# A change to a kernel

A Trainium2 kernel in Tile. Each change is traced through the code before it is run; then its result is given, and at the end why.

## The inputs

From the reference program:

~~~python
D_MODEL = 1024
BATCH = 1
SEQ = 512
DEPTH = 1
CHUNK = 64
Q_BLOCK = 128
D_A = D_MODEL // 2
N_A = 64
H_A = D_A // N_A
LORA_W = max(32, int(round(1.8 * D_A ** 0.5 / 32)) * 32)
LORA_A = max(32, int(round(1.8 * D_A ** 0.5 / 32)) * 32)
LORA_G = max(32, int(round(0.6 * D_A ** 0.8 / 32)) * 32)
LNX_EPS = 64e-5
D_B = D_MODEL // 2
HD_B = 64
H_B = D_B // HD_B
D_FF = ((8 * D_MODEL // 3 + 255) // 256) * 256
RMS_EPS = 1e-6
SHIFT_COLS = 3 * D_A + LORA_W + LORA_A + LORA_G
FOX_COLS = 3 * D_B + H_B
IN_COLS = SHIFT_COLS + FOX_COLS + 2 * D_MODEL
kernel_name = "rwkv7_fox_gated_macaron_block"
_drawn_inputs = setup_inputs
def setup_inputs(seed: int = 0) -> dict:
    key = jax.random.key(seed)
    ks = jax.random.split(key, 28)
    L = DEPTH
    f32 = jnp.float32
    def nrm(k, shape, scale):
        return jax.random.normal(k, shape, f32) * scale
    def gain(k, shape):
        return 1.0 + 0.05 * jax.random.normal(k, shape, f32)
    return {
        "x": nrm(ks[0], (BATCH, SEQ, D_MODEL), 1.0),
        "ffn1_norm": gain(ks[1], (L, D_MODEL)),
        "ffn1_w1": nrm(ks[2], (L, D_MODEL, D_FF), D_MODEL ** -0.5),
        "ffn1_w3": nrm(ks[3], (L, D_MODEL, D_FF), D_MODEL ** -0.5),
        "ffn1_w2": nrm(ks[4], (L, D_FF, D_MODEL), D_FF ** -0.5),
        "mix_norm": gain(ks[5], (L, D_MODEL)),
        "w_in": nrm(ks[6], (L, D_MODEL, IN_COLS), D_MODEL ** -0.5),
        "shift_mu": jax.random.uniform(ks[7], (L, SHIFT_COLS), f32),
        "rwkv_w0": jax.random.uniform(ks[8], (L, D_A), f32, -6.5, -1.5),
        "rwkv_w_up": nrm(ks[9], (L, LORA_W, D_A), 0.5 * LORA_W ** -0.5),
        "rwkv_a0": nrm(ks[10], (L, D_A), 0.1),
        "rwkv_a_up": nrm(ks[11], (L, LORA_A, D_A), LORA_A ** -0.5),
        "rwkv_g_up": nrm(ks[12], (L, LORA_G, D_A), LORA_G ** -0.5),
        "rwkv_k_k": 0.85 + 0.05 * jax.random.normal(ks[13], (L, D_A), f32),
        "rwkv_k_a": gain(ks[14], (L, D_A)),
        "rwkv_r_k": nrm(ks[15], (L, H_A, N_A), 0.1),
        "rwkv_lnx_g": gain(ks[16], (L, D_A)),
        "rwkv_lnx_b": nrm(ks[17], (L, D_A), 0.02),
        "rwkv_proj": nrm(ks[18], (L, D_A, D_MODEL), D_A ** -0.5),
        "fox_f_bias": 2.0 + 0.5 * jax.random.normal(ks[19], (L, H_B), f32),
        "fox_q_norm": gain(ks[20], (L, HD_B)),
        "fox_k_norm": gain(ks[21], (L, HD_B)),
        "fox_proj": nrm(ks[22], (L, D_B, D_MODEL), D_B ** -0.5),
        "w_out": nrm(ks[23], (L, D_MODEL, D_MODEL), D_MODEL ** -0.5),
        "ffn2_norm": gain(ks[24], (L, D_MODEL)),
        "ffn2_w1": nrm(ks[25], (L, D_MODEL, D_FF), D_MODEL ** -0.5),
        "ffn2_w3": nrm(ks[26], (L, D_MODEL, D_FF), D_MODEL ** -0.5),
        "ffn2_w2": nrm(ks[27], (L, D_FF, D_MODEL), D_FF ** -0.5),
        "final_norm": gain(jax.random.fold_in(key, 99), (D_MODEL,)),
    }
def setup_inputs(seed=0):
    import zlib
    import numpy as np
    out = dict(_drawn_inputs(seed))
    spreads = {}
    factors = {'rwkv_w_up': 8.0,
     'rwkv_a0': 5.371,
     'rwkv_k_k': 4.188,
     'rwkv_k_a': 3.855,
     'rwkv_lnx_g': 4.191,
     'rwkv_lnx_b': 8.0,
     'fox_q_norm': 7.86,
     'fox_k_norm': 8.0,
     'ffn2_norm': 3.047}
    for name, (base, spread) in spreads.items():
        noise = np.random.default_rng([zlib.crc32(name.encode()), seed]).standard_normal(out[name].shape)
        drawn = base * np.exp(spread * noise) if base else spread * noise
        out[name] = __import__('jax').numpy.asarray(drawn.astype(out[name].dtype))
    for name, factor in factors.items():
        out[name] = (out[name] * factor).astype(out[name].dtype)
    return out
~~~

## The kernel

This version passes the check below. Parts that the changes do not touch are left out, as marked.

~~~python
import math
from contextlib import ExitStack
import concourse.bass as bass
import concourse.tile as tile
from concourse import mybir
from concourse.masks import make_identity
from concourse._compat import with_exitstack
F32 = mybir.dt.float32
F32R = mybir.dt.float32r
BF16 = mybir.dt.bfloat16
AF = mybir.ActivationFunctionType
ALU = mybir.AluOpType
AX = mybir.AxisListType
PSUM = bass.MemoryType.PSUM
DRAM = bass.MemoryType.DRAM
P = 128
T = 512
D = 1024
KD = D // P
# ... lines 20 to 22 left out
NP = DA // P
C = 32
NC = T // C
# ... lines 26 to 32 left out
PAR_Q, PAR_K, PAR_F = 66, 67, 68
PAR_N = 69
PAD = 32
COL_W = 3 * DA
COL_G = COL_W + 64
COL_Q = COL_W + 160
COL_KF = COL_Q + 512
# ... lines 40 to 50 left out
):
    nc = tc.nc
    dve, act, pool, pe = nc.vector, nc.scalar, nc.gpsimd, nc.tensor
    cp = ctx.enter_context(tc.tile_pool(name="cp", bufs=1))
    xp = ctx.enter_context(tc.tile_pool(name="xp", bufs=1))
    wp = ctx.enter_context(tc.tile_pool(name="wp", bufs=2))
    tp = ctx.enter_context(tc.tile_pool(name="tp", bufs=4))
    pm = ctx.enter_context(tc.tile_pool(name="pm", bufs=2, space=PSUM))
    pr = ctx.enter_context(tc.tile_pool(name="pr", bufs=3, space=PSUM))
    pf = ctx.enter_context(tc.tile_pool(name="pf", bufs=3, space=PSUM))
    dp = ctx.enter_context(tc.tile_pool(name="dp", bufs=1, space=DRAM))
    def bank(name, pool_=None):
        pool_ = pool_ or pm
        return pool_.tile([P, T], F32, tag="b", name=name)
    def tmp(name, shape=(P, T), dt=F32, tag="t", **kw):
        return tp.tile(list(shape), dt, tag=tag, name=name, **kw)
    ident = cp.tile([P, P], F32, name="ident")
# ... lines 68 to 83 left out
    epsr = cp.tile([P, 1], F32, name="epsr")
# ... lines 85 to 90 left out
    sel = cp.tile([P, 8], F32, name="sel")
    def load_raw(aps, kt, n, raw=None, keep=False):
        if raw is None:
            raw = wp.tile([P, kt, n], F32, tag="raw", name="raw", bufs=4)
        for c0, src in aps:
            got = nc.sync.dma_start(raw[:, :, c0:c0 + src.shape[1]],
                                    src.rearrange("(k p) c -> p k c", p=P))
            if keep:
                tc.keep_in_program_order(got)
        return raw
    def split_w(raw, kt, n, eng=None, own=None):
        if own is None:
            hi = wp.tile([P, kt, n], F32R, tag="whi", name="whi", bufs=2)
            lo = wp.tile([P, kt, n], F32R, tag="wlo", name="wlo", bufs=2)
        elif isinstance(own, int):
            hi, lo = [xp.tile([P, kt, n], F32R, tag=f"x{i}{own}", name=f"own{i}{own}") for i in "hl"]
        else:
            hi, lo = own
        act.copy(hi[:], raw[:])
        (eng or dve).tensor_tensor(lo[:], raw[:], hi[:].bitcast(F32), op=ALU.subtract)
        return hi, lo
    def load_w(aps, kt, n, eng=None, own=None, keep=False):
        return split_w(load_raw(aps, kt, n, keep=keep), kt, n, eng, own)
    def mm3(ps, whi, wlo, xhi, xlo, first, last, keep=False):
# ... lines 115 to 130 left out
        for i, part in enumerate(parts):
# ... lines 132 to 146 left out
    class Norm:
        def __init__(s, gain):
            s.hi, s.lo, s.gain, s.n = [None] * KD, [None] * KD, gain, 0
            s.acc = None
            s.rstd = None
        def scale(s, c, eng=None):
# ... lines 153 to 162 left out
        def square(s, c, eng=None):
            if s.n == 0:
                s.acc = xp.tile([P, T], F32, tag="acc", name="acc", bufs=2)
                act.activation(s.acc[:], xT[c][:], AF.Square)
            else:
                sq = tmp("sq")
                act.activation(sq[:], xT[c][:], AF.Square)
                if s.n < KD - 1:
                    s.tail = (eng or pool).tensor_tensor(s.acc[:], s.acc[:], sq[:], op=ALU.add)
                else:
                    s.last = sq
            s.n += 1
# ... lines 175 to 183 left out
        def root(s):
            ln = tmp("rln")
            ln_act(ln[:], s.ps[:], bias=epsr[:, 0:1], scale=1.0 / D)
            s.rstd = xp.tile([P, T], F32, tag="rstd", name="rstd")
# ... lines 188 to 192 left out
        def cols(s, ps, whi, wlo, m, holes=(), ks=range(KD)):
# ... lines 194 to 200 left out
    def pc(i):
        return par[:, i:i + 1]
# ... lines 203 to 205 left out
    for _ in range(8):
# ... lines 207 to 211 left out
    with tc.tile_pool(name="x0", bufs=1) as x0:
        keep = tc.keep_in_program_order
# ... lines 214 to 229 left out
        def copy(c):
            keep(act.copy(xT[c][:], xtps[c][:]))
        def part(c, lo, eng=dve):
# ... lines 233 to 252 left out
        for _ in range(4):
# ... lines 254 to 314 left out
        for k in range(4, KD):
            for n in range(3):
                done = product(1, k, n)
        first.append([i.ins for i in (hi3, lo3, done)])
# ... lines 319 to 328 left out
    def f32(ap):
        return ap.bitcast(F32)
# ... lines 331 to 376 left out
    class Seven:
        def __init__(s, nrm, w1, w3, hp, store, place, own, area, both, half, mid, out):
            s.nrm, s.w, s.hp, s.store, s.place = nrm, (w1, w3), hp, store, place
            s.area, s.mid, s.out = area, mid, out
            s.S = area[:, 0:4 * T].rearrange("p (b n) -> p b n", n=T)
            s.bh, s.bl = [both[:, i * 2 * T:(i + 1) * 2 * T] for i in range(2)]
            s.dh, s.dl = [half[:, i * T:(i + 1) * T] for i in range(2)]
            s.tags = [f"e{j}" for j in range(2 * own)] + [f"h{i}{j}" for j in range(KF - 8 + own, KF) for i in "hl"]
            s.E = [[], [], [], []]
            s.ready = {}
            s.carry = [[], [], []]
# ... lines 388 to 427 left out
        def run(s, j, kind, nxt):
# ... lines 429 to 432 left out
            new = {}
# ... lines 434 to 478 left out
            rstd = s.nrm.rstd
# ... lines 480 to 485 left out
            if kind == "S":
# ... lines 487 to 508 left out
                ws = [s.flat(ah, 0, 4), s.bh[:, 0:T], s.bh[:, T:2 * T], s.flat(ah, 4, 8), s.flat(ch, 0, 4), s.dh, s.flat(ch, 4, 8)]
# ... lines 510 to 565 left out
        def last(s):
# ... lines 567 to 569 left out
    keep = tc.keep_in_program_order
    def ffn(nrm, w1, w3, w2, nxt, during=(), first=None, final=None, seven=None):
        with tc.tile_pool(name="hp", bufs=1) as hp:
            hh, hl, done = [], [], []
# ... lines 574 to 576 left out
            def place_h(j):
                got = []
                for i in "hl":
                    n = 2 * (j - 10) + (i == "l")
                    pool_, tag = (rtp, f"{seven['stream']}{n}") if 0 <= n < KD else (hp, f"h{i}{j}")
                    got.append(pool_.tile([P, T], F32R, name=f"h{i}{j}", tag=tag))
# ... lines 583 to 610 left out
            for j in range(KF):
                c0 = j * P
# ... lines 613 to 625 left out
                else:
# ... lines 627 to 630 left out
                    for ps, w, ready in ((pa, w1, got[0]), (pb, w3, got[1])):
                        with ExitStack() as order:
                            for i in behind if early else ():
                                order.enter_context(tc.issue_after(i))
                            mms = nrm.cols(ps[:], *(ready or load_w([(0, w[0][:, c0:c0 + P])], KD, P)), P, gates)
                        if early and w is w1:
                            with tc.issue_after(mms[-1].ins):
# ... lines 638 to 646 left out
                if j in during:
                    with tc.issue_after(pin.ins):
                        during[j]()
                done.append((j, pa, pb))
                if nrm.rstd is not None:
                    evacuate()
                for n in range(2):
                    if sv and j == seven["sums"][n]:
                        with ExitStack() as order:
                            for i in sv.end if first else ():
                                order.enter_context(tc.issue_after(i.ins))
# ... lines 658 to 663 left out
            for m in range(KD - (final is not None)):
                ps = bank("pd")
                for k0, kn in cuts:
                    wh, wl = load_w([(0, w2[0][k0 * P:(k0 + kn) * P, m * P:(m + 1) * P])], kn, P)
# ... lines 668 to 670 left out
                if sv:
                    o = tmp("fo")
                    dve.tensor_tensor(o[:], ps[:], nrm.rstd[:], op=ALU.mult)
                dve.scalar_tensor_tensor(xT[m][:], o[:], 0.5, xT[m][:], op0=ALU.mult, op1=ALU.add)
                nxt(m)
            if final is not None:
                m = KD - 1
                quarters = [(k0, min(4, KF - k0)) for k0 in range(0, KF, 4)]
                ws = [load_w([(0, w2[0][k0 * P:(k0 + kn) * P, m * P:(m + 1) * P])], kn, P, own=i)
                      for i, (k0, kn) in enumerate(quarters)]
                for h in range(2):
                    ps = bank("pd")
                    cols = slice(h * T // 2, (h + 1) * T // 2)
                    for (k0, kn), (wh, wl) in zip(quarters, ws):
# ... lines 685 to 688 left out
                    if sv:
                        o = tmp("fo")[:, 0:T // 2]
                        dve.tensor_tensor(o, ps[:, 0:T // 2], nrm.rstd[:, cols], op=ALU.mult)
                    dve.scalar_tensor_tensor(xT[m][:, cols], o, 0.5, xT[m][:, cols], op0=ALU.mult, op1=ALU.add)
                    final(h)
    mix = Norm(PAR_MIX)
    xsave = dp.tile([KD, P, T], F32, name="xsave")
    def mix_add(c):
        nc.gpsimd.dma_start(xsave[c], xT[c][:])
        mix.add(c)
    def early_places(hp):
        return (hp.tile([P, 4 * T], F32, name="wsum")[:], hp.tile([P, 4 * T], F32R, name="wtwo")[:],
                hp.tile([P, D], F32R, name="wone")[:], xp.tile([P, T], F32, name="mid", tag="acc", bufs=2)[:], tmp("gate")[:])
# ... lines 702 to 704 left out
    def win(c0, n=P):
        return [(0, W[:, c0:c0 + n])]
    nrm2 = Norm(PAR_FFN2)
    with ExitStack() as mx:
        rp = mx.enter_context(tc.tile_pool(name="rp", bufs=1))
        sctx = ExitStack()
        sp = sctx.enter_context(tc.tile_pool(name="sp", bufs=1))
        G = [[sp.tile([P, NC, 2, C], F32, name=f"G{p}{q}", tag=f"G{p}{q}") for q in range(2)] for p in range(NP)]
        BKs = [sp.tile([P, NC, 2, C], F32, name=f"BK{p}", tag=f"BK{p}") for p in range(NP)]
# ... lines 714 to 718 left out
        Tall = sp.tile([P, 2 * C * C], F32, name="Tall", tag="Tall")
        nka = rp.tile([P, NP], F32, name="nka")
        dve.tensor_scalar(nka[:], par[:, PAR_KA:PAR_KA + NP], -1.0, None, op0=ALU.mult)
        tiny = rp.tile([P, PAD], F32, name="tiny")
# ... lines 723 to 726 left out
        PC = rp.tile([P, NP, NC], F32, name="PC")
        def shifted(o, src, rows, mu):
            act.activation(o[0:rows, :], src[0:rows, :], AF.Copy, scale=omu[0:rows, mu - PAR_MU:mu - PAR_MU + 1])
            dve.scalar_tensor_tensor(o[0:rows, 1:T], src[0:rows, 0:T - 1], pc(mu)[0:rows, :], o[0:rows, 1:T],
                                     op0=ALU.mult, op1=ALU.add)
        mix.gather()
        psa, psg = bank("pl"), bank("pl")
        mms = mix.cols(psa[0:72, :], *load_w([(0, W[:, COL_W:COL_W + 64]), (64, W[:, COL_F:COL_F + 8])], KD, 72), 72)
        wg = load_w(win(COL_G, 96), KD, 96)
        with tc.issue_after(mms[-1].ins):
            mms = mix.cols(psg[0:96, :], *wg, 96, ks=range(2))
        with tc.issue_after(mms[-1].ins):
            total = mix.sums()
        with tc.issue_after(total.ins):
            mix.cols(psg[0:96, :], *wg, 96, ks=range(2, KD))
        mix.root()
        tc.keep_in_program_order(act.preload_act_table_set("sigmoid_and_others"))
        rc = rp.tile([P, NB], F32, name="rc")
        rps = bank("rct", pr)
        for b in range(NB):
            pe.transpose(rps[:, b * P:(b + 1) * P], mix.rstd[:, b * P:(b + 1) * P], ident[:])
        dve.tensor_copy(rc[:], rps[:, 0:T:P])
        la = rp.tile([P, T], F32, name="la", tag="la")
        lg = tmp("lg")
        lgsave = dp.tile([96, T], F32, name="lgsave")
        fz = la
        def normed(ps, rows=P):
            u = tmp("u")
            dve.tensor_tensor(u[0:rows, :], ps[0:rows, :], mix.rstd[0:rows, :], op=ALU.mult)
            return u
        u = normed(psa, 72)
        shifted(la, u, 64, PAR_MUA)
        dve.tensor_scalar(fz[64:72, :], u[64:72, :], pc(PAR_F)[64:72, :], None, op0=ALU.add)
        u = normed(psg, 96)
        shifted(lg, u, 96, PAR_MUG)
        act.activation(la[0:32, :], la[0:32, :], AF.Tanh)
# ... lines 763 to 765 left out
        act.copy(lw[q0], la[q0, :])
        act.copy(lw[q2], la[q0, :])
        dve.tensor_tensor(lw[q1], la[q0, :], f32(lw[q0]), op=ALU.subtract)
        act.copy(lx[q1], la[q1, :])
        act.copy(lx[q0], la[q1, :])
        dve.tensor_tensor(lx[q2], la[q1, :], f32(lx[q1]), op=ALU.subtract)
# ... lines 772 to 774 left out
        for p in range(NP):
            za.append((zslots[2 * p], zslots[2 * p + 1]))
            for i, (w_, x_, par0, o) in enumerate(((uw, lw, PAR_W0, zslots[2 * p]), (ux, lx, PAR_A0, zslots[2 * p + 1]))):
                ps = bank("pz", (pr, pf)[i])
                pe.matmul(ps[:], w_[0:96, p * P:(p + 1) * P], x_[0:96, :], start=True, stop=True)
                tc.keep_in_program_order(act.activation(o, ps[:], AF.Sigmoid, bias=pc(par0 + p)))
# ... lines 781 to 784 left out
        t2 = pctx.enter_context(tc.tile_pool(name="t2", bufs=1, side="right"))
        cmask = t2.tile([P, T], F32, name="cmask")
        pool.memset(cmask[:], 1.0)
        pool.memset(cmask[:].rearrange("p (c t) -> p c t", t=C)[:, :, 0:1], 0.0)
        Ld = dp.tile([P, C, C], F32, name="Ld")
        Td = dp.tile([P, C, C], F32, name="Td")
# ... lines 791 to 793 left out
        ch = lambda t: t[:].rearrange("p (c t) -> p c t", t=C)
        alt = {"Pi": Tall[:, 0:T], "kk": Tall[:, T:2 * T], "Pp": Tall[:, 2 * T:2 * T + NC * (C + 1)]}
        def prep(name, p, n=T):
            if p % 2 == 0:
                return alt[name]
            t = t2.tile([P, n], F32, name=name, tag=name)
            return t[:]
        def work(name, dt=F32):
            late = name in ("kka", "rk", "bon")
            return t2.tile([P, T], dt, name=name, tag="sb" if late else "sa", bufs=3 if late else 5)
        def column(c0, p, o, mu):
            ps = bank("pk")
            mms = mix.cols(ps[:], *load_w(win(c0 + p * P), KD, P), P)
            u = t2.tile([P, T], F32, name="u", tag="u", bufs=3)
            dve.tensor_tensor(u[:], ps[:], mix.rstd[:], op=ALU.mult)
# ... lines 809 to 811 left out
        def plain_gate(m):
            ps = bank("pgt")
            mms = mix.cols(ps[:], *load_w(win(COL_GA + m * P), KD, P), P)
            g = xp.tile([P, T], F32, tag="acc", name="gs", bufs=2)
            if m < NP:
                dve.tensor_tensor(g[:], ps[:], mix.rstd[:], op=ALU.mult)
            else:
                act.copy(g[:], ps[:])
            nc.gpsimd.dma_start(gsave[m], g[:])
            return mms
        def step(p):
            if p % 3 == 0:
                k, r = spare[2], spare[3]
            else:
                k, r = [t2.tile([P, T], F32, name=f"{n}{p}")[:] for n in "kr"]
# ... lines 827 to 831 left out
            act.activation(kk[:], k[:], AF.Copy, scale=pc(PAR_KK + p))
            sq = work("ksq")
            act.activation(sq[:], kk[:], AF.Square)
            hi, lo = work("khi", F32R), work("klo", F32R)
            split(hi[:], lo[:], sq[:])
            t = work("kt")
            act.activation(t[:], a[:], AF.Identity, bias=nka[:, p:p + 1], scale=pc(PAR_KA + p))
            dve.scalar_tensor_tensor(k[:], t[:], 1.0, k[:], op0=ALU.add, op1=ALU.mult)
            dve.tensor_tensor_scan(cz[:], cmask[:], cz[:], initial=0.0, op0=ALU.mult, op1=ALU.add)
            Pp = prep("Pp", p, NC * (C + 1)).rearrange("p (c t) -> p c t", t=C + 1)
            pool.memset(Pp[:, :, 0:1], 1.0)
            Pi = prep("Pi", p)
            with tc.issue_after(logs.ins):
                act.activation(Pi[:], cz[:], AF.Exp, scale=DEC)
                act.activation(Pp[:, :, 1:C + 1], ch(cz), AF.Exp, scale=-DEC)
            pool.tensor_copy(PC[:, p, :], Pp[:, :, C])
            dve.tensor_tensor(BK[:, :, 1, :], ch(k), ch(Pi), op=ALU.mult)
            mms = column(0, p, r, 0)
            ps = bank("pn", pf)
            with tc.issue_after(mms[2].ins):
                pe.matmul(ps[:], bonesr[:], hi[:], start=True, stop=False)
                pe.matmul(ps[:], bonesr[:], lo[:], start=False, stop=True)
            rn = work("krn")
            act.activation(rn[:], ps[:], AF.Relu, bias=tiny[:, 1:2])
            with tc.issue_after(logs.ins):
                act.activation(rn[:], rn[:], AF.Ln, bias=tiny[:, 0:1])
            act.activation(rn[:], rn[:], AF.Exp, scale=-0.5)
            dve.tensor_tensor(kk[:], kk[:], rn[:], op=ALU.mult)
# ... lines 860 to 862 left out
            for q in range(2):
                s = slice(q * 64, (q + 1) * 64)
                dve.scalar_tensor_tensor(G[p][q][s, :, 0, :], ch(kk)[s], -1.0, Pp[s, :, 0:C],
                                         op0=ALU.mult, op1=ALU.mult)
            for q in range(2):
                s = slice(q * 64, (q + 1) * 64)
                dve.tensor_tensor(G[p][q][s, :, 1, :], ch(r)[s], Pp[s, :, 1:C + 1], op=ALU.mult)
            column(2 * DA, p, v, 8)
            mms = plain_gate(p)
            gps = [pr.tile([P, 8, 2, C], F32, tag="b", name="gp") for _ in range(2)]
            for a_ in range(2):
                with tc.issue_after(mms[5].ins):
# ... lines 875 to 881 left out
                for q in range(2):
                    g = (a_ + q) % 2
                    o = slice((1 - q) * 64, (2 - q) * 64)
                    dve.tensor_tensor(
                        G[p][q][o, g * 8:(g + 1) * 8].rearrange("p c a t -> p c (a t)"),
                        gps[g][o].rearrange("p c a t -> p c (a t)"),
                        gmask[o].rearrange("p a t -> p (a t)").unsqueeze(1).broadcast_to([64, 8, 2 * C]),
                        op=ALU.mult)
            for q in range(2):
                r0 = (1 - q) * 64
                un = (q * NP + p) * NC
                nc.gpsimd.dma_start(Ld[un:un + NC].rearrange("c s t -> s c t"), G[p][q][r0:r0 + C, :, 0, :])
                pool.memset(G[p][q][r0:r0 + C, :, 0, :], 0.0)
            rk = work("rk")
            dve.scalar_tensor_tensor(rk[:], r[:], pc(PAR_RK + p), k[:], op0=ALU.mult, op1=ALU.mult)
            ps = bank("pn", pr)
            hi, lo = work("rhi", F32R), work("rlo", F32R)
            split(hi[:], lo[:], rk[:])
            with tc.issue_after(gm.ins):
# ... lines 901 to 904 left out
            act.activation(bon[:], bon[:], AF.Identity, bias=pc(PAR_LB + p))
# ... lines 906 to 909 left out
        t2 = fctx.enter_context(tc.tile_pool(name="fx", bufs=1, side="right"))
        Lu = Ls[:].rearrange("p a b -> p (a b)").rearrange("p (s t) -> p s t", t=C)
        nc.gpsimd.dma_start(Lu, Ld[:])
        pool.memset(Tall[:], 0.0)
        TT = t2.tile([P, 2 * T], F32, tag="pt", name="TT")
        pool.memset(TT[:], 0.0)
        pool.memset(TT[:, 0:C * C:C + 1], 1.0)
        TT = TT[:].rearrange("p (a b) -> p a b", b=C)
        prod = t2.tile([P, C * C // 4], F32, name="prod", tag="tr", bufs=2)
        for t in range(C - 1):
            n, m = t + 1, C - 1 - t
            pv = prod[:, 0:n * m].rearrange("p (a b) -> p a b", b=m)
            dve.tensor_tensor(pv, TT[:, 0:n, t:t + 1].broadcast_to([P, n, m]),
                              Lu[:, t, n:C].unsqueeze(1).broadcast_to([P, n, m]), op=ALU.mult)
            inv = dve.tensor_tensor(TT[:, 0:n, n:C], TT[:, 0:n, n:C], pv, op=ALU.add)
        tw = nc.scalar.dma_start(Td[:], TT)
        Tb = Tall[:].rearrange("p (a c t) -> p a c t", a=2, c=NC)
        tv = Td[:].rearrange("(q i u) s t -> q i s u t", q=2, i=2)
        for i in range(2):
            for q in range(2):
                o = i * 64 + q * C
                (nc.scalar, nc.gpsimd)[q].dma_start(
                    Tb[o:o + C].rearrange("p a c t -> p (a c) t")[:, :, q * C:(q + 1) * C], tv[q, i])
        def heads():
            return [(p, q) for p in range(NP) for q in range(2)]
        def half(q):
            return slice(q * 64, (q + 1) * 64)
        def load_qk(p):
            both = []
            for c0, par0 in ((COL_Q, PAR_Q), (COL_KF, PAR_K)):
                o = t2.tile([P, T], F32, name=f"qk{c0}{p}", tag=f"qk{c0}{p}")
                ps = bank("pq")
                mix.cols(ps[:], *load_w(win(c0 + p * P), KD, P), P)
                act.copy(o[:], ps[:])
                both.append((o, par0))
            qks[p] = both
        def square_of(p, n):
            o = qks[p][n][0]
            if p < NP // 2:
                dve.tensor_tensor(o[:], o[:], mix.rstd[:], op=ALU.mult)
            sq = tmp("qsq")
            act.activation(sq[:], o[:], AF.Square)
            return halved(sq[:])
        def head_sum(p, n, part):
# ... lines 954 to 966 stand in the diff
        vps = [bank(f"pv{b}", q_) for b, q_ in zip(range(NB), (pm, pm, pf, pf))]
        for kg, (wh, wl) in enumerate(vw):
            for b in range(NB):
                bs = slice(b * P, (b + 1) * P)
                for k in range(2):
                    kk = kg * 2 + k
                    mm3(vps[b][:], mix.hi[kk][:, bs], mix.lo[kk][:, bs], wh[:, k, :], wl[:, k, :],
                        kk == 0, kk == KD - 1)
        for b in range(NB):
            o = vts[b]
            act.activation(o[:], vps[b][:], AF.Copy, scale=rc[:, b:b + 1])
            vt.append(o)
        plain_gate(NP)
        plain_gate(NP + 1)
        load_qk(0)
        load_qk(1)
        ahead = plain_gate(NP + 2)[-1]
        klc = [t2.tile([P, T], F32R, name=f"klc{q}", tag=f"klc{q}") for q in range(2)]
        def forget():
            FR = slice(64, 72)
            nf = tmp("nf", (72, T))
            act.activation(nf[FR, :], fz[FR, :], AF.Abs)
            act.activation(nf[FR, :], nf[FR, :], AF.Exp, scale=-1.0)
            act.activation(nf[FR, :], nf[FR, :], AF.Ln, bias=onec[FR, 0:1])
            dve.scalar_tensor_tensor(nf[FR, :], fz[FR, :], 0.0, nf[FR, :], op0=ALU.min, op1=ALU.subtract)
            dve.tensor_tensor_scan(fz[FR, :], ones[FR, 0:1].broadcast_to([8, T]), nf[FR, :], initial=0.0, op0=ALU.mult, op1=ALU.subtract)
            for q in range(2):
                o = (1 - q) * 64
                pool.memset(f32(klc[q][:]), 0.0)
                dve.tensor_copy(klc[q][o:o + 8, :], fz[FR, :])
            for q in range(2):
                o = (1 - q) * 64
                dve.tensor_tensor(klc[q][o + 32:o + 40, :], fz[FR, :], f32(klc[0][FR, :]), op=ALU.subtract)
        with tc.issue_after(inv.ins):
            first_part = square_of(0, 0)
            forget()
        RD = [sp.tile([P, 2, NP, 2, 64], F32, name=f"RD{i}", tag=f"RD{i}") for i in range(4)]
        Rs, Ds = [RD[i // 2][:, i % 2] for i in range(4)], [RD[2 + i // 2][:, i % 2] for i in range(4)]
        for q in range(2):
            pool.memset(Rs[0][half(q), :, q, :], 0.0)
            for i in range(4):
                o = (1 - q) * 64
                pool.memset(Rs[i][o:o + 32, :, q, :], 0.0)
# ... lines 1010 to 1015 stand in the diff
                keep(pe.transpose(vp[0:64, p].rearrange("p a b -> p (a b)"), vs[p][:, c * C:(c + 2) * C], ident[:]))
            bp = pr.tile([P, NP, 2, 64], F32, tag="b", name="bp")
# ... lines 1018 to 1048 stand in the diff
                s.at = {b: sum(c + 1 for c in s.bl[:j]) * P for j, b in enumerate(s.bl)}
                s.w = sum(b + 1 for b in s.bl) * P
            def logits(s):
                qa, kb, mx_ = pairs[s.p]
                s.lps = []
                for q in range(2):
                    lp = pf.tile([P, T], F32, tag="b", name="lp")
                    s.lps.append(lp)
                    for b in s.bl:
                        n, bs = (b + 1) * P, slice(b * P, (b + 1) * P)
                        l = lp[:, s.at[b]:s.at[b] + n]
                        keep(pe.matmul(l, qa[q][:, bs], kb[q][:, 0:n], start=True, stop=False))
                        keep(pe.matmul(l, qb[q][:, bs], klc[q][:, 0:n], start=False, stop=False))
                        keep(pe.matmul(l[:, b * P:n], identb[:], dmask[:], start=False, stop=True))
            def weights(s):
                for q in range(2):
                    pt, mx = pts[:, q], pairs[s.p][2][q]
                    for b in s.bl:
                        n, mb = (b + 1) * P, mx[:, b:b + 1]
# ... lines 1068 to 1087 stand in the diff
                    for k in range(b + 1):
                        o = s.at[b] + k * P
                        for q in range(2):
# ... lines 1091 to 1133 stand in the diff
            n = min(n, left[0])
# ... lines 1135 to 1147 stand in the diff
            xps = pr.tile([P, 2, 64], F32, tag="b", name="xps")
            for p, q in heads():
                o = (p // 2) * 64 + q * C
                keep(pe.matmul(xps[o:o + C, p % 2, :], G[p][q][:, c, 0, :], R[:, p, q, :], start=True, stop=True,
                               tile_position=(0, o)))
            Xs = sp.tile([P, 2, 64], F32, tag="Xs", name="Xs", bufs=2)
            dve.tensor_copy(Xs[:], xps[:])
            return Xs
# ... lines 1156 to 1163 stand in the diff
            R, Rn, Dt = Rs[c % 4], Rs[(c + 1) % 4], Ds[c % 4]
# ... lines 1165 to 1192 stand in the diff
                    keep(pe.matmul(sps[half(q), p, :], Dt[:, p, q, :], R[:, p, q, :], start=True, stop=True))
                for q in range(2):
                    decay = dve.tensor_tensor(Rn[half(q), :, q, :], sps[half(q)],
                                              PC[half(q), :, c:c + 1].broadcast_to([64, NP, 64]), op=ALU.mult)
# ... lines 1197 to 1210 stand in the diff
            wh, wl = w
            ps = bank("ppj")
            for k in range(NP):
                for n, (a, b) in enumerate(((wh, 0), (wh, 1), (wl, 0))):
                    keep(pe.matmul(ps[:], a[:, k, :], y[k][b], start=k == 0 and n == 0, stop=k == NP - 1 and n == 2))
            return ps
        def halves(tiles):
            return [t[:, i * 8:(i + 1) * 8].rearrange("p c a t -> p (c a t)") for t in tiles for i in range(2)]
        with tc.issue_after(qks["tanh"].ins):
            logs = act.preload_act_table_set("natural_log_exp_and_others")
        gslot = halves([g for gg in G for g in gg])
        tslot = [Tall[:, i * T:(i + 1) * T] for i in range(4)]
        ya = [duo(f"BK{p}", f"ya{p}", F32R) for p in range(NP)]
        ya = [[t[:, i] for i in range(2)] for t in ya]
        gup = gslot[10]
        nc.sync.dma_start(gup[0:96, :], rwkv_g_up[0])
        lg = gslot[11]
        nc.sync.dma_start(lg[0:96, :], lgsave[:])
        bons = gslot[12:16]
        for p in range(NP):
            nc.sync.dma_start(bons[p], bsave[p])
        parts = [[t2.tile([P, T], F32R, tag=f"{n}{q}", name=f"y{n}{q}")[:] for q in range(2)] for n in ("qa", "kb", "klc")]
        parts.append([rp.tile([P, T], F32R, tag="la", name="yla")[:], t2.tile([P, T], F32R, tag="qb1", name="yqb")[:]])
        for p in range(NP):
            split(*parts[p], vs[p])
        ybs = []
        for p in range(NP):
            o = vtp.tile([P, T], F32R, name=f"yh{p}", tag=f"vt{p}")
            l = t2.tile([P, T], F32R, name=f"yl{p}", tag=f"qk{COL_KF}{p}")
            split(o[:], l[:], yb[p][:])
            ybs.append((o[:], l[:]))
        def fox(m):
            g = gslot[m]
# ... lines 1244 to 1247 left out
        def centred(p, pool_):
            yc = bank("yc", pool_)
            for i in range(2):
                keep(pe.matmul(yc[:], center[:], parts[p][i], start=i == 0, stop=i == 1))
            ycs.append(yc)
        def squared(p):
            sq = gslot[8 + p % 2]
            act.activation(sq, ycs[p][:], AF.Square)
            sums.append(halved(sq))
        def summing(p):
            ps = bank("pg", pf)
            for i in range(2):
                keep(pe.matmul(ps[:], bonesr[:], sums[p][i][:], start=i == 0, stop=i == 1))
            rn = tslot[p]
            with tc.issue_after(logs.ins):
                act.activation(rn, ps[:], AF.Ln, bias=epsl[:, 0:1], scale=1.0 / 64)
                act.activation(rn, rn, AF.Exp, scale=-0.5)
        def normed_y(p):
            y = vs[p]
            dve.tensor_tensor(y, ycs[p][:], tslot[p], op=ALU.mult)
            dve.scalar_tensor_tensor(y, y, pc(PAR_LG + p), bons[p], op0=ALU.mult, op1=ALU.add)
            ps = bank("pg", pf)
# ... lines 1270 to 1273 left out
        for p in range(NP):
            centred(p, pr if p < 3 else pf)
# ... lines 1276 to 1288 left out
        def ahead_of(m):
            with tc.issue_after(squares.ins):
                rw.append(proj_w(m, rwkv_proj, own=m))
# ... lines 1292 to 1297 left out
        parted = normed_y(3)
# ... lines 1299 to 1304 left out
        slot = [h[:, i] for h in [duo(f"RD{p}", f"ga{p}") for p in range(NP)] for i in range(2)]
        for m in range(KD):
            nc.gpsimd.dma_start(slot[m], gsave[m])
            if NP <= m < NP + 3:
                dve.tensor_tensor(slot[m], slot[m], mix.rstd[:], op=ALU.mult)
        def late_tanh(m, behind):
            if m < NP + 3:
                with tc.issue_after(behind.ins):
                    act.activation(slot[m], slot[m], AF.Tanh, scale=0.5)
        for m in range(3):
            late_tanh(m, parted)
        rtp = ctx.enter_context(tc.tile_pool(name="xr2", bufs=1, side="right"))
# ... lines 1317 to 1323 left out
        for m in range(KD):
# ... lines 1325 to 1328 left out
            ms.append((mh[m], ml[m]))
            late_tanh(m + 3, split(*ms[m], g))
        for m in range(KD):
            wh, wl = load_w([(0, w_out[0][:, m * P:(m + 1) * P])], KD, P)
            ps = bank("pw")
# ... lines 1334 to 1338 left out
    fp = ctx.enter_context(tc.tile_pool(name="fin", bufs=1, side="right"))
# ... lines 1340 to 1344 left out
    def after():
        fin["fg"] = fp.tile([P, D], F32, name="fg", tag="fg")
        nc.gpsimd.dma_start(fin["fg"][:], final_norm.unsqueeze(0).broadcast_to([P, D]))
        fin["O"] = [fp.tile([P, NB, D // 2], F32, name=f"O{i}", tag=f"O{i}") for i in range(2)]
        fin["acc"] = fp.tile([P, T], F32, name="facc", tag="facc")
        fin["sq7"] = fp.tile([P, T], F32, name="sq7", tag="sq7")
        fin["fr"] = fp.tile([P, 44], F32, name="fr", tag="fr")
    def tokens(m, b0, nb):
        ps = pr.tile([P, nb, P], F32, tag="b", name="ot")
        for b in range(nb):
            pe.transpose(ps[:, b, :], xT[m][:, (b0 + b) * P:(b0 + b + 1) * P], ident[:])
        ms_ = slice(m * P, (m + 1) * P)
        dve.tensor_tensor(fin["O"][m // 4][:, b0:b0 + nb, m % 4 * P:(m % 4 + 1) * P], ps[:], fin["fg"][:, ms_].unsqueeze(1).broadcast_to([P, nb, P]), op=ALU.mult)
    def almost(m):
        if m == 0:
            tc.keep_in_program_order(act.preload_act_table_set("natural_log_exp_and_others"))
            act.activation(fin["acc"][:], xT[m][:], AF.Square)
        else:
            sq = tmp("osq")
            act.activation(sq[:], xT[m][:], AF.Square)
            pool.tensor_tensor(fin["acc"][:], fin["acc"][:], sq[:], op=ALU.add)
        tokens(m, 0, NB)
    def final(h):
        m, b0 = KD - 1, 2 * h
        hs = slice(b0 * P, (b0 + 2) * P)
        act.activation(fin["sq7"][:, hs], xT[m][:, hs], AF.Square)
        ps = bank("os", pf)
        for b in (b0, b0 + 1):
            for t, st in ((fin["acc"], True), (fin["sq7"], False)):
                pe.matmul(ps[:, b:b + 1], t[:, b * P:(b + 1) * P], ones[:, 0:1], start=st, stop=not st)
        tokens(m, b0, 2)
        r = fin["fr"][:, b0:b0 + 2]
        act.activation(r, ps[:, b0:b0 + 2], AF.Ln, bias=epsr[:, 0:1], scale=1.0 / D)
        act.activation(r, r, AF.Exp, scale=-0.5)
        for b, c, e in ((b0, 0, dve), (b0 + 1, 1, act), (b0, 1, dve), (b0 + 1, 0, dve)):
            o = fin["O"][c][:, b]
            if e is act:
                act.activation(o, o, AF.Copy, scale=fin["fr"][:, b:b + 1])
# ... lines 1383 to 1391 left out
def kernel(**inputs):
# ... lines 1393 to 1397 left out
    for name in _INS:
        a = np.ascontiguousarray(inputs[name])
        arrays[f"in_{name}_dram"] = a
        args.append(nc.dram_tensor(f"in_{name}_dram", a.shape, mybir.dt.from_np(a.dtype), kind="ExternalInput").ap())
# ... lines 1402 to 1406 left out
~~~

## The check

Each version is built for the chip and then run in the instruction-level simulator with its race detector on. The run must end, and the outputs must be finite and agree with the reference within bounds. A version can fail by a data race, a semaphore race, a deadlock, NaN or inf, wrong values, a read of memory that it has not written, or a refusal by the build. The simulator fills memory that was never written with NaN and refuses most reads of bytes that still belong to an earlier tile. Tile gives a tile its slot at its first write; tiles of one tag take their slots in the order in which the code first writes them, while other ready work may be reordered; a deadlock over slots is found when the kernel is built.

## Change 1, to the kernel above

~~~diff
--- before.py
+++ after.py
@@ -954,13 +954,17 @@
             ps = bank("pq2")
             for i in range(2):
                 keep(pe.matmul(ps[:], bonesr[:], part[i][:], start=i == 0, stop=i == 1))
-            o, par0 = qks[p][n]
-            rn = tmp("qrn")
-            act.activation(rn[:], ps[:], AF.Ln, bias=epsr[:, 0:1], scale=1.0 / 64)
-            qks["last"] = act.activation(rn[:], rn[:], AF.Exp, scale=-0.5)
-            dve.scalar_tensor_tensor(o[:], o[:], pc(par0), rn[:], op0=ALU.mult, op1=ALU.mult)
-            qks[p][n] = o
-            qks["normed"] = qks.get("normed", 0) + 1
+            def rooted():
+                o, par0 = qks[p][n]
+                rn = tmp("qrn")
+                act.activation(rn[:], ps[:], AF.Ln, bias=epsr[:, 0:1], scale=1.0 / 64)
+                qks["last"] = act.activation(rn[:], rn[:], AF.Exp, scale=-0.5)
+                qks["normed"] = qks.get("normed", 0) + 1
+                def scaled():
+                    dve.scalar_tensor_tensor(o[:], o[:], pc(par0), rn[:], op0=ALU.mult, op1=ALU.mult)
+                    qks[p][n] = o
+                side.insert(0, (0.7, scaled))
+            return rooted
         qks = {}
         vw = [load_w([(0, W[k0 * P:(k0 + 2) * P, COL_VF:COL_VF + 512])], 2, 512, dve) for k0 in range(0, KD, 2)]
         vt = []
@@ -1010,6 +1014,12 @@
                 pool.tensor_copy(Ds[i][half(q), :, q, :],
                                  ident[half(q), half(q)].unsqueeze(1).broadcast_to([64, NP, 64]))
         keep = tc.keep_in_program_order
+        class Kept:
+            def __init__(s, eng):
+                s.eng = eng
+            def __getattr__(s, name):
+                f = getattr(s.eng, name)
+                return lambda *a, **k: keep(f(*a, **k))
         def stage(c, keep=keep):
             vp = pr.tile([P, NP, 2, 64], F32, tag="b", name="vp")
             for p in range(NP):
@@ -1018,31 +1028,48 @@
             for p in range(NP):
                 keep(pe.transpose(bp[:, p].rearrange("p a b -> p (a b)"),
                                   BKs[p][:, c:c + 2].rearrange("p c a b -> p (c a b)"), ident[:]))
+            return vp, bp
+        def stage_v(c, vp):
             for j in range(2):
-                Rj, Dj = Rs[(c + j) % 4], Ds[(c + j) % 4]
                 for q in range(2):
                     o = 32 + (1 - q) * 64
-                    act.copy(Rj[o:o + 32, :, q, :], vp[j * C:(j + 1) * C, :, q, :])
-                    act.copy(Dj[half(1 - q), :, q, :], bp[half(j), :, q, :])
+                    act.copy(Rs[(c + j) % 4][o:o + 32, :, q, :], vp[j * C:(j + 1) * C, :, q, :])
+        def stage_b(c, bp):
+            for j in range(2):
+                for q in range(2):
+                    act.copy(Ds[(c + j) % 4][half(1 - q), :, q, :], bp[half(j), :, q, :])
         pts = t2.tile([P, 2, T], F32, tag="pt", name="pts")
         qb = [rp.tile([P, T], F32R, name="qb0", tag="la"), t2.tile([P, T], F32R, name="qb1", tag="qb1")]
         yb, pairs = [], {}
+        side = []
+        def flush(budget):
+            while side and budget > 0:
+                cost, do = side.pop(0)
+                do()
+                budget -= cost
         def operands(p):
-            qp, kp = qks[p]
             qa = [t2.tile([P, T], F32R, tag=f"qa{q}", name=f"qa{q}") for q in range(2)]
             kb = [t2.tile([P, T], F32R, tag=f"kb{q}", name=f"kb{q}") for q in range(2)]
-            for q in range(2):
-                h_, g_ = half(q), half(1 - q)
-                h = 2 * p + q
+            mx_ = [tp.tile([P, PAD], F32, tag=f"mx{q}", name=f"mx{q}", bufs=2) for q in range(2)]
+            pairs[p] = qa, kb, mx_
+            def high(q):
+                qp, h_ = qks[p][0], half(q)
                 act.copy(qa[q][h_, :], qp[h_, :])
-                dve.tensor_tensor(qa[q][g_, :], qp[h_, :], f32(qa[q][h_, :]), op=ALU.subtract)
+                act.copy(qb[q][h_, :], qp[h_, :])
+            def keys(q):
+                kp, h_, g_ = qks[p][1], half(q), half(1 - q)
                 dve.tensor_copy(kb[q][h_, :], kp[h_, :])
                 dve.tensor_copy(kb[q][g_, :], kp[h_, :])
+            def low(q):
+                qp, h_, g_ = qks[p][0], half(q), half(1 - q)
+                dve.tensor_tensor(qa[q][g_, :], qp[h_, :], f32(qa[q][h_, :]), op=ALU.subtract)
+                dve.tensor_copy(qb[q][g_, :], sel[g_, 2 * p + q:2 * p + q + 1].broadcast_to([64, T]))
+            def low_keys(q):
+                kp, h_ = qks[p][1], half(q)
                 dve.tensor_tensor(klc[q][h_, :], kp[h_, :], f32(kb[q][h_, :]), op=ALU.subtract)
-                act.copy(qb[q][h_, :], qp[h_, :])
-                dve.tensor_copy(qb[q][g_, :], sel[g_, h:h + 1].broadcast_to([64, T]))
-            mx_ = [tp.tile([P, PAD], F32, tag=f"mx{q}", name=f"mx{q}", bufs=2) for q in range(2)]
-            pairs[p] = qa, kb, mx_
+            for do, cost in ((high, 0.1), (keys, 0.9), (low, 1.1), (low_keys, 0.7)):
+                for q in range(2):
+                    side.append((cost, lambda do=do, q=q: do(q)))
         class Unit:
             def __init__(s, p, i):
                 s.p, s.i, s.bl = p, i, ((0, 1), (2,), (3,))[i]
@@ -1068,20 +1095,22 @@
                         l = s.lps[q][:, s.at[b]:s.at[b] + n]
                         dve.tensor_reduce(mb, l, axis=AX.X, op=ALU.max, negate=True)
                         act.activation(pt[:, s.at[b]:s.at[b] + n], l, AF.Exp, bias=mb, accum_out=mx[:, NB + b:NB + b + 1])
+            def scaled(s):
+                for q in range(2):
+                    pt, mx = pts[:, q], pairs[s.p][2][q]
                     sb_ = mx[:, NB + s.bl[0]:NB + s.bl[-1] + 1]
                     dve.reciprocal(sb_, sb_)
                     for b in s.bl:
                         v = pt[:, s.at[b]:s.at[b] + (b + 1) * P]
                         dve.tensor_scalar(v, v, mx[:, NB + b:NB + b + 1], None, op0=ALU.mult)
             def turned(s):
-                s.trs = []
                 for q in range(2):
-                    tpp = s.lps[q]
                     for k in range(s.w // P):
-                        keep(pe.transpose(tpp[:, k * P:(k + 1) * P], pts[:, q, k * P:(k + 1) * P], ident[:]))
-                    tr = t2.tile([P, T], F32, tag="tr", name="tr", bufs=2)
-                    act.copy(tr[:, 0:s.w], tpp[:, 0:s.w])
-                    s.trs.append(tr)
+                        keep(pe.transpose(s.lps[q][:, k * P:(k + 1) * P], pts[:, q, k * P:(k + 1) * P], ident[:]))
+            def copied(s):
+                s.trs = [t2.tile([P, T], F32, tag="tr", name="tr", bufs=2) for q in range(2)]
+                for q in range(2):
+                    act.copy(s.trs[q][:, 0:s.w], s.lps[q][:, 0:s.w])
             def values(s):
                 av, qp = s.lps[1], qks[s.p][0]
                 for j, b in enumerate(s.bl):
@@ -1091,43 +1120,49 @@
                             h = 2 * s.p + q
                             keep(pe.matmul(av[half(q), j * P:(j + 1) * P], vt[k][:, h * 64:(h + 1) * 64],
                                            s.trs[q][:, o:o + P], start=k == 0, stop=k == b))
+            def done(s):
+                av, qp = s.lps[1], qks[s.p][0]
                 dve.tensor_copy(qp[:, s.bl[0] * P:(s.bl[-1] + 1) * P], av[:, 0:len(s.bl) * P])
                 if s.i == 2:
                     yb.append(qp)
         units = [Unit(p, i) for p in range(NP) for i in range(3)]
         to_norm, parted, late = [], [], []
         tasks = [("qk", p, n) for p in (2, 3) for n in range(2)] + [("gate", n + NP + 3, 0) for n in range(9)]
-        def task_w(t):
+        def raw_of(t):
             c0 = (COL_Q, COL_KF)[t[2]] + t[1] * P if t[0] == "qk" else COL_GA + t[1] * P
-            return load_w(win(c0), KD, P)
+            return load_raw(win(c0), KD, P)
+        raws = [raw_of(t) for t in tasks[0:3]]
+        ws = [split_w(raws.pop(0), KD, P)]
         def tanhs():
             while late and qks["normed"] == 2 * NP:
                 m, g = late.pop(0)
-                with tc.issue_after(qks["last"].ins):
-                    qks["tanh"] = act.activation(g[:], g[:], AF.Tanh, scale=0.5)
+                qks["tanh"] = act.activation(g[:], g[:], AF.Tanh, scale=0.5)
                 nc.sync.dma_start(gsave[m], g[:])
         def wide():
-            w = task_w(tasks[0])
             for n, t in enumerate(tasks):
-                nw = task_w(tasks[n + 1]) if n + 1 < len(tasks) else None
+                w = ws.pop(0)
+                if n + 3 < len(tasks):
+                    raws.append(raw_of(tasks[n + 3]))
+                if n + 1 < len(tasks):
+                    side.insert(0, (1.25, lambda: ws.append(split_w(raws.pop(0), KD, P))))
                 ps = bank("pq" if t[0] == "qk" else "pgt")
                 for k in range(KD):
                     mm3(ps[:], w[0][:, k, :], w[1][:, k, :], mix.hi[k][:], mix.lo[k][:], k == 0, k == KD - 1, True)
                     if k < KD - 1:
                         yield
-                w = nw
-                if t[0] == "qk":
-                    o = t2.tile([P, T], F32, name=f"qk{t[2]}{t[1]}", tag=f"qk{(COL_Q, COL_KF)[t[2]]}{t[1]}")
-                    dve.tensor_tensor(o[:], ps[:], mix.rstd[:], op=ALU.mult)
-                    qks.setdefault(t[1], []).append((o, (PAR_Q, PAR_K)[t[2]]))
-                    to_norm.append(t[1:])
-                else:
-                    g = xp.tile([P, T], F32, tag="acc", name="gs", bufs=2)
-                    dve.tensor_tensor(g[:], ps[:], mix.rstd[:], op=ALU.mult)
-                    late.append((t[1], g))
-                    tanhs()
+                def evacuated(t=t, ps=ps):
+                    if t[0] == "qk":
+                        o = t2.tile([P, T], F32, name=f"qk{t[2]}{t[1]}", tag=f"qk{(COL_Q, COL_KF)[t[2]]}{t[1]}")
+                        dve.tensor_tensor(o[:], ps[:], mix.rstd[:], op=ALU.mult)
+                        qks.setdefault(t[1], []).append((o, (PAR_Q, PAR_K)[t[2]]))
+                        to_norm.append(t[1:])
+                    else:
+                        g = xp.tile([P, T], F32, tag="acc", name="gs", bufs=2)
+                        dve.tensor_tensor(g[:], ps[:], mix.rstd[:], op=ALU.mult)
+                        late.append((t[1], g))
+                        tanhs()
+                side.insert(0, (0.7, evacuated))
                 yield
-        stage(0, lambda i: i)
         products = wide()
         left = [KD * len(tasks)]
         def some(n):
@@ -1135,13 +1170,17 @@
             left[0] -= n
             for _ in range(n):
                 next(products)
-        def head_sums():
-            if parted:
-                head_sum(*parted.pop())
-            if to_norm:
+        def square():
+            if to_norm and not parted:
                 t = to_norm.pop(0)
                 parted.append((*t, square_of(*t)))
-            tanhs()
+        def head_sums():
+            if not parted:
+                return None
+            return head_sum(*parted.pop())
+        v0, b0 = stage(0, lambda i: i)
+        stage_v(0, v0)
+        stage_b(0, b0)
         some_of = [(3, 1, 3)] * 16
         def read(c):
             R = Rs[c % 4]
@@ -1156,8 +1195,9 @@
         places = (1, 2, 3, 5, 6, 7, 9, 10, 11, 12, 13, 14)
         def unit(n):
             return units[places.index(n)] if n in places else None
+        dve, act = Kept(nc.vector), Kept(nc.scalar)
         parted.append((0, 0, first_part))
-        to_norm.append((0, 1))
+        to_norm.extend([(0, 1), (1, 0), (1, 1)])
         with tc.issue_after(ahead.ins):
             Xs = read(0)
         for c in range(NC):
@@ -1165,28 +1205,41 @@
             cs = slice(c * C, (c + 1) * C)
             u, v = unit(c - 1), unit(c)
             n = some_of[c]
-            if c % 2 == 0 and c + 2 < NC:
-                stage(c + 2)
+            if c in (1, 4, 8, 12):
+                operands((1, 4, 8, 12).index(c))
+            new = c % 2 == 0 and c + 2 < NC
+            if new:
+                vp, bp = stage(c + 2)
+            flush(3)
+            square()
             some(n[0])
+            if new:
+                stage_v(c + 2, vp)
             if u:
                 u.turned()
             else:
-                head_sums()
+                ends = head_sums()
             ups = pr.tile([P, 2, 64], F32, tag="b", name="ups")
             for p in range(NP):
                 h = half(p // 2)
                 keep(pe.matmul(ups[h, p % 2, :], Tb[h, p % 2, c, :], Xs[h, p % 2, :], start=True, stop=True))
+            if u:
+                u.copied()
             for i in range(2):
                 act.copy(R[64:96, 2 * i:2 * i + 2, 0, :], ups[64 * i:64 * i + 32])
                 act.copy(R[0:32, 2 * i:2 * i + 2, 1, :], ups[64 * i + 32:64 * i + 64])
             some(n[1])
-            if c in (1, 4, 8, 12):
-                operands((1, 4, 8, 12).index(c))
+            if not u and ends:
+                ends()
+                square()
+            flush(1.4)
             if v:
                 v.logits()
                 v.weights()
             some(n[2])
-            head_sums()
+            if new:
+                stage_b(c + 2, bp)
+            ends = head_sums()
             if c + 1 < NC:
                 sps = pr.tile([P, NP, 64], F32, tag="b", name="sps")
                 for p, q in heads():
@@ -1197,14 +1250,20 @@
             yps = pr.tile([P, NP, C], F32, tag="b", name="yps")
             for p, q in heads():
                 keep(pe.matmul(yps[half(q), p, :], R[:, p, q, :], G[p][q][:, c, 1, :], start=True, stop=True))
+            if v:
+                v.scaled()
             act.copy(V4[:, :, cs], yps[:])
             if u:
                 u.values()
+            if ends:
+                ends()
             if c + 1 < NC:
                 Xs = read(c + 1)
-            if c == 0:
-                with tc.issue_after(decay.ins):
-                    to_norm.extend([(1, 0), (1, 1)])
+            if u:
+                u.done()
+            tanhs()
+        flush(1000)
+        dve, act = nc.vector, nc.scalar
         def proj_w(m, wt, own=None):
             return load_w([(0, wt[0][:, m * P:(m + 1) * P])], NP, P, own=own, keep=wt is rwkv_proj or m > 3)
         def proj(w, y):
~~~

### Trace

1. The diff, hunk by hunk.
 - `head_sum`: the Ln/Exp and the DVE scaling move into closures `rooted` and `scaled`; `scaled` is put at the front of `side`. Buffers: PSUM `pq2`, tmp `qrn`, `qks`.
 - `Kept` is added; `stage` now returns `vp, bp`, and its copies move to `stage_v` and `stage_b` (pool `pr`).
 - `side` and `flush(budget)` are added; `operands` queues its pieces (`qa`, `kb`, `qb`, `klc`) on `side`.
 - `Unit` is split into `weights`, `scaled`, `turned`, `copied`, `values`, `done` (pool `pf`, tags `pt`, `tr`).
 - `wide`: raw loads run three tasks ahead (tag `raw`, 4 slots), the weight split is put on `side`, and the evacuation of `ps` is put on `side`.
 - `head_sums` is split into `square` and a part that returns `rooted`.
 - Main loop: `dve` and `act` become `Kept`; `flush(3)` and `flush(1.4)` run in each trip; the two `operands` and staging positions move; the `to_norm` list starts with three entries.

2. `Kept` first. `dve, act = Kept(nc.vector), Kept(nc.scalar)` rebinds locals of the kernel function, and the closures (`scaled`, `evacuated`, `split_w`) look these names up when called. Every DVE and ACT instruction of the loop therefore goes through `keep`, which is `tc.keep_in_program_order`. The PE matmuls of the loop, `mm3(..., True)` included, are kept as well. So each of the three engines has its order fixed as the code issues it. Whether `keep` returns the instruction that `qks["tanh"].ins` needs is not printed; `stage(0, lambda i: i)` stands in for it as an identity, which fits a returning function.

3. Weights of `wide`. `ws` starts with the split of task 0. Each task takes 8 calls of `next`: seven yields for k = 0..6, then k = 7 with the last yield. Task n starts at call 8n+1 and pops `ws`; the split for n+1 is put at the front there. Is it always flushed before call 8n+9? At most 4 calls (3 + 1) lie between two flushes, and a flush pops at least the front entries. For task 1: the split goes in at call 1, and `flush(1.4)` in trip 0 pops `scaled` (0.7), then the split (1.25), before call 9. `ws` is not empty when popped in that trip. The raw slots: three raws, one consumed at once, and one new load per task, at most 3 or 4 live for `bufs=4`. This closes.

4. PSUM pool `pm`: `tc.tile_pool(name="pm", bufs=2, space=PSUM)`, and `bank` defaults to `pm` with tag "b". `ps = bank("pq2")` and `ps = bank("pq" if ... else "pgt")` thus share two slots. Before the change the evacuation was issued directly after the last matmul, and the Ln directly after the head sum. Now both are deferred. Can three be live at once?

5. Trip 0 by hand.
 - `flush(3)`: `side` is empty. `square()`: `parted` holds (0,0), nothing is done.
 - `some(3)`: calls 1-3, `pq` of task 0 takes slot A; split 1 goes on `side`.
 - No `u`, so `head_sums()` issues `pq2` for (0,0), slot B; `some(1)` is call 4; `ends()` issues Ln and Exp, which frees B, and queues `scaled`; `square()` prepares (0,1).
 - `flush(1.4)` does `scaled` and split 1. `some(3)`: calls 5-7.
 - `head_sums()` issues `pq2` for (0,1) in B; `ends()` later frees B and queues `scaled` for (0,1).
 Two live at most; nothing sticks.

6. Trip 1 by hand. `operands(0)` appends eight entries. `flush(3)` does `scaled` 0.7, `high` twice, `keys` twice (2.7 in all), then one `low`. Left: one `low`, two `low_keys`. `square()` finds `parted` empty and moves (1,0) into it.
 - `some(3)` is calls 8, 9, 10. Call 8 finishes task 0 and inserts `evacuated` for it at the front. Call 9 starts task 1, inserts split 2 in front, and writes a new `pq` in slot B. Slot A is still held by task 0, not evacuated.
 - `u = unit(0)`: 0 is not in `places`, so `u` is None and `head_sums()` issues `pq2` for (1,0). It is the third tile of tag "b" in `pm`. Its first matmul must wait for slot A, freed only by the evacuation of task 0 (slot B is freed only after task 1 ends).

7. Does the evacuation come out in time? Next in code: the `ups` matmuls, the ACT copies, call 11 and then `ends()`. That issues Ln on `pq2` and `side.insert(0, (0.7, scaled))`. `side` is now `scaled` (1,0), split 2 (1.25), `evacuated` task 0, `low`, and so on. `flush(1.4)`: `scaled` leaves 0.7, split 2 leaves -0.55, stop. `evacuated` is not issued in this flush at all.

8. Can DVE still reach it by reordering? `scaled` reads `rn`, which ACT writes from `pq2`, which PE writes after slot A is released. `evacuated` is a kept DVE instruction behind that kept `scaled`. Later trip 1 DVE work, such as `dve.tensor_reduce` on `logits` results, needs PE matmuls kept behind `pq2` and stands before the evacuation as well. So: `pq2` matmul waits for slot A; slot A waits for `evacuated`; `evacuated` follows `scaled` on DVE; `scaled` needs Exp, Ln, `pq2`. The cycle is closed, with no other free slot.

9. Could `pq2` get its slot ahead of task 1's `pq`? Tiles of one tag are first written in code order, and both writers are kept PE matmuls: call 9 precedes `head_sums()`. No. Could a wider pool help? `bufs=2` is printed, and `pool_` is not passed.

10. Remaining places, briefly. `Unit.copied` takes two `tr` slots after `turned`; the `values` of the previous unit were issued the trip before, so they are released. `keys` reads `qks[p][1]` after its `scaled`, since the latter sits at the front; `low_keys` writes `klc` halves before `logits` of trip 1 only if flushed: after the first flush `low` and two `low_keys` remain behind the three front entries, so `logits` in trip 1 can be issued before `klc` rows are written. That would leave a value fault, but a build that finds the slot cycle stops before any value is computed.

11. Weighing. The slot cycle in trip 1 follows from printed lines on every schedule, since PE and DVE order are both fixed. The `klc` fault, though likely, is met only at run time. The forecast is that the build finds a deadlock over the `pm` slots.

Verdict before the run: it deadlocks (chance of passing: 4 in 100).

### Result

The version deadlocked.

~~~text
DeadlockException: Deadlock detected!
Tile ga0_7060 (needed by I-7064, InstDMACopy from kernel.py::1366) is waiting for a slot of tag 'RD0' of pool 'sp' (bufs=1); all of that tag's slots are held by RD0_4841.
Tile ga2_7062 (needed by I-7068, InstDMACopy from kernel.py::1366) is waiting for a slot of tag 'RD2' of pool 'sp' (bufs=1); all of that tag's slots are held by RD2_4843.
Tile ga1_7061 (needed by I-7066, InstDMACopy from kernel.py::1366) is waiting for a slot of tag 'RD1' of pool 'sp' (bufs=1); all of that tag's slots are held by RD1_4842.
Tile ga3_7063 (needed by I-7072, InstDMACopy from kernel.py::1366) is waiting for a slot of tag 'RD3' of pool 'sp' (bufs=1); all of that tag's slots are held by RD3_4844.
Tile raw_5329 (needed by I-5330, InstDMACopy from kernel.py::96) is waiting for a slot of tag 'raw' (without tag= or offset=, a tile's tag is its name) of pool 'wp' (bufs=4); all of that tag's slots are held by raw_4870, raw_4915, raw_5039, raw_5181.
Tile pq2_5048 (needed by I-5049, InstMatmult from kernel.py::956) is waiting for a slot of tag 'b' of pool 'pm' (bufs=2); all of that tag's slots are held by pq_4917, pq_5041.
If the tiles on a line above must be live at the same time, raise bufs= for their tag or give some of them another tag.
  line 1462, in kernel: with tile.TileContext(nc, schedule_with_timeline_sim=True) as tc:
~~~

## Trying a fix

Steps 6 to 8 found it: pq2_5048 is the (1, 0) sum, pq_4917 task 0 and pq_5041 task 1, filling `pm`. The `raw` and `RD` lines are consequences. The next task must first issue a pending evacuation; step 10's unfinished operands must be flushed before each pair's first logits.

~~~diff
--- before.py
+++ after.py
@@ -1162,6 +1162,10 @@
                         late.append((t[1], g))
                         tanhs()
-                side.insert(0, (0.7, evacuated))
+                item = (0.7, evacuated)
+                side.insert(0, item)
                 yield
+                if item in side:
+                    side.remove(item)
+                    evacuated()
         products = wide()
         left = [KD * len(tasks)]
@@ -1233,5 +1237,5 @@
                 ends()
                 square()
-            flush(1.4)
+            flush(1000 if v and v.i == 0 else 1.4)
             if v:
                 v.logits()
~~~

At call 9 task 0 is evacuated before task 1 takes its bank, so at most one projection and one `pq2` hold `pm`. Trips 1, 5, 9 and 12 drain all operand pieces before the pair's first logits; in trip 1 one `low` and both `low_keys` would otherwise be missing. No space is added, and splits come no later. The eighth norm falls in trip 5, in time for the two `acc` slots. Left-out helpers remain the risk; a pass is likely. Chance of passing: 80 in 100.

The patched version passed the check.

The pass confirms that with both edits the kernel builds without the deadlock and passes in the simulator (not on a chip). The early evacuation cures the slot cycle; the drain alone would leave it, since `scaled` still precedes `evacuated`. The drain is argued from the code, and no run tested either edit alone. Given up: the deferral where the next task starts first, and the budget in trips 1, 5, 9 and 12, also for splits and evacuations.

## Why change 1 failed

When all slots of a tag are held and engine order is kept, whatever frees the slot that a new tile waits for must be issued before anything on the same engine that depends on that tile, directly or through other engines. This follows from `bufs=2`, from `Kept` and from the message.

Before the change, Ln followed the head sum at once, and the `pq` evacuation followed its last matmul before the yield.

The operand pieces, which the failed build did not report, need their own rule: all of a pair's pieces must be issued before its first `logits`, which a budget alone does not ensure.

On a chip. The build stops while the instructions are being ordered, so no program exists and nothing reaches a chip.

The trace in hindsight. The forecast was right, and steps 6 to 8 decided it: calls 8, 9 and 10, then the third "b" tile.

Step 10 falls short. It lists the late `low` but names only "a value fault" from the `klc` rows. The `low` that is left is the one for q=1, so the `g_` halves of `qa[1]` and `qb[1]` have no write by `low` before `logits` reads them; a read of unwritten bytes is likely (not run).

The first result also settles step 2's doubt about what `keep` returns. The message names instructions from `kernel.py::1366`, the `ga` DMAs, which the code issues after it reads `qks["tanh"].ins`; the `Kept` wrapper therefore returned an object with `.ins`.

To carry over. When an evacuation is deferred to a queue in a kernel with kept engine order, count the live tiles of each shared tag call by call. Where all slots are held, check that nothing that depends on the newly requested tile, even through other engines as `scaled` does, stands ahead of the evacuation that frees its slot on the same engine.
